# A change to a kernel

A Trainium2 kernel in raw Bass. Each change is traced through the code before it is run; then its result is given, and at the end why.

## The inputs

From the reference program:

~~~python
D_MODEL = 1024
BATCH = 1
SEQ = 512
DEPTH = 2
HEAD_DIM = 64
ROPE_THETA = 500000.0
ROT_DIMS = HEAD_DIM // 4
NORM_EPS = 1e-6
D_FF = 2816
Q_BLOCK = 128
MASK_BIG = 1e30
NSA_HEADS = 8
NSA_KV_GROUPS = 2
NSA_HPG = NSA_HEADS // NSA_KV_GROUPS
CMP_LEN = 32
CMP_STRIDE = 16
CMP_HIDDEN = 2 * HEAD_DIM
SEL_LEN = 64
SEL_TOPN = 16
SEL_LOCAL = 2
WIN_LEN = 512
DIL_HEADS = 8
DIL_PAIRS = ((128, 1), (512, 4), (2048, 16))
MLA_HEADS = 16
MLA_Q_RANK = 256
MLA_KV_RANK = 128
MLA_NOPE = 64
MLA_ROPE = 32
MLA_V = 64
NSA_Q_W = NSA_HEADS * HEAD_DIM
NSA_KV_W = NSA_KV_GROUPS * HEAD_DIM
NSA_GATE_W = 3 * NSA_HEADS
DIL_W = DIL_HEADS * HEAD_DIM
EVEN_IN_SPLITS = (NSA_Q_W,) + (NSA_KV_W,) * 6 + (NSA_GATE_W,) + (DIL_W,) * 3
EVEN_IN_W = sum(EVEN_IN_SPLITS)
EVEN_OUT_W = NSA_Q_W + DIL_W
MLA_IN_W = MLA_Q_RANK + MLA_KV_RANK + MLA_ROPE
N_EVEN = (DEPTH + 1) // 2
N_ODD = DEPTH // 2
CTX_LEN = 256
GRID_W = 64
N_MIXERS = 3
MIXER_POOL = 0
MIXER_ATTN = 1
MIXER_RET = 2
ATTN_HEADS = 8
def setup_inputs(seed=0):
    out = dict(first_inputs(seed))
    for name, value in second_inputs(seed + 1).items():
        if name != "x":
            out[name + "_2"] = value
    return out
def setup_inputs(seed=0):
    import zlib
    import numpy as np
    out = dict(_drawn_inputs(seed))
    spreads = {}
    factors = {'ffn1_norm': 4.299,
     'ffn2_norm': 4.75,
     'mix_norm': 6.912,
     'nsa_cmp_pos_k': 8.0,
     'nsa_cmp_pos_v': 2.686,
     'mla_q_norm': 8.0,
     'mla_kv_norm': 8.0,
     'final_norm': 2.759,
     'ctx_2': 5.181,
     'ada_b_2': 3.743,
     'pool_b_2': 8.0,
     'pool_scale_2': 3.966,
     'attn_q_gain_2': 8.0,
     'attn_k_gain_2': 8.0,
     'ffn_conv_b_2': 32.722}
    for name, (base, spread) in spreads.items():
        noise = np.random.default_rng([zlib.crc32(name.encode()), seed]).standard_normal(out[name].shape)
        drawn = base * np.exp(spread * noise) if base else spread * noise
        out[name] = jnp.asarray(drawn.astype(out[name].dtype))
    for name, factor in factors.items():
        out[name] = (out[name] * factor).astype(out[name].dtype)
    return out
~~~

## The kernel

This version passes the check below. Parts that the changes do not touch are left out, as marked.

~~~python
from contextlib import ExitStack
import concourse.bass as bass
from concourse import mybir
import numpy as np
F32 = mybir.dt.float32
F32R = mybir.dt.float32r
ALU = mybir.AluOpType
ACT = mybir.ActivationFunctionType
AX = mybir.AxisListType
P = 128
D_MODEL = 1024
KT = D_MODEL // P
# ... lines 13 to 16 left out
HD = 64
# ... lines 18 to 21 left out
CHUNK = 1024
EPS = 1e-6
CMP_LEN, CMP_STRIDE = 32, 16
N_CMP = SEQ // CMP_STRIDE - CMP_LEN // CMP_STRIDE + 1
# ... lines 26 to 39 left out
def rotation(rows, cos, sin, heads):
    cos[:], sin[:] = 1.0, 0.0
    for first, half, ang in heads:
# ... lines 43 to 45 left out
        for d in range(half):
            rows[first + half + d, first + d] = -1.0
            rows[first + d, first + half + d] = 1.0
# ... lines 49 to 79 left out
VECTOR_GROUPS = []
# ... lines 81 to 97 left out
        self.sem, self.planned = sem, 0
    def plan(self, n):
        first = self.planned
        self.planned += n
        return first
class Phase:
    def __init__(self, kind, first=0, n=0, half=0, norm=None, stream=None, mod=None, layer=None, wg=None, wu=None, wd=None,
                 xT=None, x_sig=None, T=None, xin=0, units=0, full=False, per_t=0, tab_in=0, work=None, mask=None, dim=0, heads=None,
                 later=(), ada=None):
        self.kind = kind
        self.first, self.n, self.half, self.norm, self.stream, self.mod, self.layer, self.wg = first, n, half, norm, stream, mod, layer, wg
# ... lines 109 to 115 stand in the diff
          "mla_w_ukv", "mla_w_out", "final_norm", "c_2", "ctx_2", "c_ctx_2", "ada_w_2", "ada_b_2", "norm_w_2",
          "pool_w_2", "pool_b_2", "pool_scale_2", "attn_w_qkv_2", "attn_q_gain_2", "attn_k_gain_2", "attn_w_o_2",
          "ffn_w_up_2", "ffn_conv_w_2", "ffn_conv_b_2", "ffn_w_down_2")
def build(nc, w, tables, out):
    ctx = ExitStack()
    with ctx:
# ... lines 122 to 136 left out
        w_raw = sb("w_raw", [P, SLOTS, CHUNK], F32)
        w_hi = sb("w_hi", [P, SLOTS, CHUNK], F32R)
        w_lo = sb("w_lo", [P, SLOTS, CHUNK], F32R)
# ... lines 140 to 149 left out
        ada = sb("ada", [P, 2, 2, 48], F32)
# ... lines 151 to 158 left out
        cond = sb("cond", [P, 2, KT], F32)
# ... lines 160 to 173 left out
        ada_raw = arena("ada_raw", [P, 3, CHUNK], F32, 53248)
        ada_acc = arena("ada_acc", [P, 2, 3 * CHUNK], F32, 65536)
        ada_turned = arena("ada_turned", [P, CHUNK], F32, 53248)
# ... lines 177 to 260 left out
        ada_full = [sem(f"ada_full{i}") for i in range(3)]
        ada_used = sem("ada_used")
# ... lines 263 to 265 left out
        x_done = sem("x_done")
# ... lines 267 to 282 left out
        trc_s = sem("trc_s")
# ... lines 284 to 344 left out
        phases = []
        bank_half = [0]
        def phase(kind, widths, **what):
            ph = Phase(kind, first=len(chunks), n=len(widths), half=bank_half[0], **what)
            ph.before = phases[-1] if phases else None
            chunks.extend(widths)
            phases.append(ph)
# ... lines 352 to 361 left out
        def x_state(stream):
            return {"x": (x_T, x_done, SEQ), "ctx": (ctx_T, c_done, CTX)}[stream]
        def norm_plan(ph, adds=KT - 1):
# ... lines 365 to 369 left out
        def side_plan(mod=None):
            side = Phase("side", mod=mod, xin=c_done.planned)
# ... lines 372 to 376 left out
        def pool_plan(tiles, v, sig, xT, T):
# ... lines 378 to 381 left out
            st.xin, st.pt0 = sig.planned, pt_s.plan(KT)
            sig.plan(KT)
            return st
        def ffn_phase(kind, wg, wu, wd, stream="x", side=None, pooled_sums=False, **what):
            ph = phase(kind, [CHUNK] * (3 * FT + (2 if kind == "conv_ctx" else 0)), wg=wg, wu=wu, wd=wd, stream=stream, **what)
            ph.xT, ph.x_sig, ph.T = x_state(stream)
            ph.xin = ph.x_sig.planned
            ph.hid = hid_ctx if kind == "conv_ctx" else hid
            if side is not None:
                ph.side = side_plan(*side)
            if kind != "conv_ctx":
                norm_plan(ph, KT if pooled_sums else KT - 1)
# ... lines 394 to 400 stand in the diff
            ph.x_sig.plan(KT)
            if kind in ("conv_ffn", "conv_ctx"):
                ph.cv0, ph.cx0 = conv_s.plan(2 * FT), cx_s.plan(2 * FT)
            bank_half[0] ^= 4
# ... lines 405 to 408 left out
        x_done.plan(KT)
# ... lines 410 to 413 left out
        trc_s.plan(len(VECTOR_GROUPS))
# ... lines 415 to 423 left out
        def out_plan(ph, hi, lo):
# ... lines 425 to 428 left out
            x_done.plan(KT)
            bank_half[0] ^= 4
        def even_phase():
            ph = phase("even", [CHUNK] * 8 + [560] * 4 + [CHUNK] * 12 + [CHUNK] * 8, norm=("mix_norm", 0))
            ph.xT, ph.x_sig, ph.T, ph.xin = x_T, x_done, SEQ, x_done.planned
# ... lines 434 to 444 left out
            def pair(f, rows):
                return F_hi(f)[rows, :], F_r[rows, f, :]
            def head(f_q, f_k, side, v, out, need, gate=None):
                rows = slice(HD * side, HD * side + HD)
                return dict(q=pair(f_q, rows), k=pair(f_k, rows), v=v, out=out, gate=gate, need=ph.qk0 + need)
# ... lines 450 to 470 left out
        def mla_phase():
            ph = phase("mla", [832] * 4 + [768] * 4 + [CHUNK] * 2 + [CHUNK] * 8, norm=("mix_norm", 8))
            ph.xT, ph.x_sig, ph.T, ph.xin = x_T, x_done, SEQ, x_done.planned
# ... lines 474 to 485 left out
        def pool_phase():
            ph = phase("pool", [CHUNK] * 2)
            ph.xin = x_done.planned
# ... lines 489 to 491 left out
        for l in range(2):
            ffn_phase("ffn", w["ffn1_w_gate"][l], w["ffn1_w_up"][l], w["ffn1_w_down"][l],
                      norm=("ffn1_norm", 8 * l), ada=(l, 0, 2), side=((), None)[l])
# ... lines 495 to 498 left out
            ffn_phase("ffn", w["ffn2_w_gate"][l], w["ffn2_w_up"][l], w["ffn2_w_down"][l],
                      norm=("ffn2_norm", 8 * l), ada=(l, 3, 2 - l), side=(None, ((0, 1, 1),))[l])
        phases[-1].pool_out = pooled
        def v_at(first, it, step):
            return first if it is None else it * step + first
        def attn_phase():
            ph = phase("attn", [CHUNK] * 16 + [CHUNK] * 8)
            ph.x_sig, ph.xin = x_done, x_done.planned
            ph.ctx = conv_x.side
            ph.ctx.T = CTX
            ph.lat = Phase("lat", xT=x_T, x_sig=x_done, T=SEQ, xin=x_done.planned, mod=(1, 0, 0), half=ph.half)
# ... lines 510 to 533 left out
        prior = phases[-1]
        conv_c = conv_phase(0, "ctx", 1, "conv_ctx")
        conv_c.input = prior.side
        conv_c.xdone0 = x_done.planned
        xs = Phase("x_pool", xin=x_done.planned)
        xs.sq0, xs.sum0, xs.ss0, xs.root0, xs.rstd0 = sq_s.plan(2 * KT), sum_s.plan(2 * KT), ss_s.plan(2), root_s.plan(2), rstd_s.plan(2)
        x_done.plan(KT)
        conv_c.xs = xs
        conv_c.pool = pool_plan(tiles_x, 0, x_done, x_T, SEQ)
        conv_c.mm0 = pool_mm_s.plan(6)
        conv_x = conv_phase(0, "x", 0, side=((1, 0, 1),), pooled_sums=True)
        conv_x.ready = True
        conv_x.ss_bank = conv_x.half
        conv_x.nrm0, conv_x.aff0 = nrm_s.plan(KT), aff_s.plan(KT)
        conv_c.after = conv_x
# ... lines 549 to 551 left out
        ph = phase("store", [])
        ph.xin = x_done.planned
        ph.tv0, ph.vt0 = tv_s.plan(8), vt_s.plan(8)
# ... lines 555 to 583 left out
        def unit_step(k):
            return 7 + 3 * k // 2
        def ctx_down(b, k):
            return b + 2 * FT + 1 + k + (k >= 2)
        for i, ph in enumerate(phases):
# ... lines 589 to 594 stand in the diff
            def load(dst, src, what):
                sp.dma_start(dst, src).then_inc(what.sem, 16)
                what.plan(16)
            def load_rows(name, ap):
                g, row, n = VECTORS[name]
                load(vec_rows[row:row + n, g, :], ap, load_v if g == 0 else load_c)
            def chunk(n, src, it=None, step=0, shape=None):
                s = n % SLOTS
                if it is not None or n >= SLOTS:
                    sp.wait_ge(lo_made.sem, v_at(n - SLOTS + 1, it, step))
# ... lines 605 to 608 left out
                sp.dma_start(dst, src).then_inc(raw_full[s].sem, 16)
# ... lines 610 to 640 left out
            for ph in phases:
# ... lines 642 to 653 left out
                elif ph.kind in ("ffn", "conv_ffn"):
                    wg = ph.wg.rearrange("(k p) f -> p k f", p=P)
                    wu = ph.wu.rearrange("(k p) f -> p k f", p=P)
                    def gate_up(f, it=None):
                        at = bass.ds(v_at(f * P, it, 2 * P), P)
                        chunk(b + 2 * f, wg[:, :, at], it, 4)
# ... lines 660 to 674 stand in the diff
                        gate_up(1, i)
                        if ph.ada is not None:
                            ada_load(1, i)
                            ada_load(2, i)
                    with sp.Fori(9, FT // 2) as i:
                        gate_up(0, i)
                        gate_up(1, i)
                    first = b + 2 * FT
                    with sp.Fori(0, (FT - 2) // 4) as i:
                        for u in range(4):
                            chunk(first + u, ph.wd[bass.ds(i * (4 * P) + u * P, P), :], i, 4)
                    for k in (FT - 2, FT - 1):
                        chunk(first + k, ph.wd[k * P:(k + 1) * P, :])
                elif ph.kind == "even":
                    win = w["ev_w_in"][0].rearrange("(k p) f -> p k f", p=P)
                    for c in range(24):
# ... lines 691 to 693 left out
                        if c == 3:
                            sp.wait_ge(x_done.sem, ph.xin)
                            for dst, name, rows in ((rope[:, 0, :], "rope_cos", P), (rope[:, 1, :], "rope_sin", P),
# ... lines 697 to 702 left out
                                sp.dma_start(dst, tables[0:rows, a:a + width]).then_inc(tab_s.sem, 16)
                    for k in range(4):
                        chunk(b + 24 + k, w["ev_w_out"][0][k * P:(k + 1) * P, :])
                    sp.wait_ge(w_used.sem, b + 24)
                    for kv, name in enumerate(("nsa_cmp_k_w1", "nsa_cmp_v_w1")):
                        src = w[name][0].rearrange("(l d) h -> d l h", d=HD)
                        for g in range(2):
                            sp.dma_start(w1[HD * g:HD * g + HD, kv, :, :], src).then_inc(w1_s.sem, 16)
                    sp.dma_start(w2[:, 0, :], w["nsa_cmp_k_w2"][0]).then_inc(w1_s.sem, 16)
                    sp.dma_start(w2[:, 1, :], w["nsa_cmp_v_w2"][0]).then_inc(w1_s.sem, 16)
                    for k in range(4, KT):
                        chunk(b + 24 + k, w["ev_w_out"][0][k * P:(k + 1) * P, :])
                elif ph.kind == "mla":
# ... lines 716 to 718 left out
                    sp.wait_ge(x_done.sem, ph.xin)
                    for dst, name in ((rope_mla[:, 0, :], "mla_cos"), (rope_mla[:, 1, :], "mla_sin"),
                                      (swap_mla[:, :], "mla_swap"), (mask_mla[:, :], "causal")):
                        a, width = TABLES[name]
                        sp.dma_start(dst, tables[:, a:a + width]).then_inc(tab_s.sem, 16)
# ... lines 724 to 726 left out
                    for c in range(2):
                        chunk(b + 8 + c, w["mla_w_ukv"][0][:, c * CHUNK:(c + 1) * CHUNK])
                    for k in range(KT):
                        chunk(b + 10 + k, w["mla_w_out"][0][k * P:(k + 1) * P, :])
                elif ph.kind == "pool":
                    for c in range(2):
                        chunk(b + c, pool_w[:, 4 * c:4 * c + 4, :])
                elif ph.kind == "attn":
                    src = w["attn_w_qkv_2"][0].rearrange("(k p) f -> p k f", p=P)
                    for c in range(16):
# ... lines 737 to 739 left out
                        if c == 3:
                            sp.wait_ge(x_done.sem, ph.xin)
                            for dst, name in ((grid[:, 0, :], "grid_cos"), (grid[:, 1, :], "grid_sin"),
                                              (swap_att[:, :], "grid_swap"), (zeros[:, :], "zeros")):
                                a, width = TABLES[name]
                                sp.dma_start(dst, tables[:, a:a + width]).then_inc(tab_s.sem, 16)
                    for k in range(KT):
                        chunk(b + 16 + k, w["attn_w_o_2"][0][k * P:(k + 1) * P, :])
                elif ph.kind == "store":
                    dst = out[0].rearrange("(c p) f -> p c f", p=P)
                    for k in range(0, KT, 2):
                        sp.wait_ge(vt_s.sem, ph.vt0 + k + 2)
                        sp.dma_start(dst[:, :, k * P:(k + 2) * P], x_out[:, :, k * P:(k + 2) * P]).then_inc(out_s.sem, 16)
                    sp.wait_ge(out_s.sem, 16 * 4)
        @block.tensor
        def _(pe):
# ... lines 756 to 760 left out
            def w_ready(n, it=None, step=0):
                pe.wait_ge(lo_made.sem, v_at(n + 1, it, step))
            def rows_to_columns(g, bank):
                rows = VECTOR_GROUPS[g]
                nc.tensor.transpose(ps[:, bank, 0:rows], vec_rows[0:rows, g, :], ident[0:rows, 0:rows]).then_inc(tr_s.sem, 1)
# ... lines 766 to 769 left out
            for k in range(KT):
                if k % 4 == 0:
                    pe.wait_ge((load_x, load_y)[k // 4].sem, (load_x, load_y)[k // 4].planned)
                if k >= 4:
                    pe.wait_ge(x_done.sem, k - 3)
# ... lines 775 to 777 left out
            def late_turns():
                pe.wait_ge(load_c.sem, load_c.planned)
                for g in range(1, len(VECTOR_GROUPS)):
                    if g == 4:
                        pe.wait_ge(trc_s.sem, 2)
                    rows_to_columns(g, 5 + (g - 1) % 3)
                for k in range(KT):
                    turn = k + 4
                    if turn - 3 < 4:
                        pe.wait_ge(trc_s.sem, turn - 1)
# ... lines 788 to 888 left out
            def fold_ada(prev, bank, taken=True):
                pe.wait_ge(ada_parts.sem, prev.part0 + 3 * prev.ada[2])
# ... lines 891 to 896 left out
                if taken:
                    pe.wait_ge(trc_s.sem, prev.trc0 + 1)
# ... lines 899 to 913 left out
            for ph in phases:
                b = ph.first
                if ph.kind == "even":
                    half = ph.half
                    for g in range(6):
# ... lines 919 to 922 left out
                        for j in range(4):
# ... lines 924 to 926 left out
                            for kk in range(2):
# ... lines 928 to 930 left out
                                for t in range(3 if g == 2 else 4):
                                    if (g, k) == (0, 0):
                                        pe.wait_ge(x_done.sem, ph.xin - KT + t + 1)
# ... lines 934 to 1012 left out
                elif ph.kind == "mla":
                    half = ph.half
                    for j in range(4):
                        n = b + j
                        w_ready(n)
                        for kk in range(2):
                            k = 2 * j + kk
                            pe.wait_ge(a_lo_s.sem, ph.al0 + k + 1)
                            for t in range(4):
                                at, width = ((0, P), (P, P), (2 * P, P), (320, 96))[t]
                                if k == 0:
                                    pe.wait_ge(x_done.sem, ph.xin - KT + t + 1)
# ... lines 1025 to 1096 left out
                elif ph.kind == "pool":
                    for m in range(KT):
                        if m % 2 == 0:
                            pe.wait_ge(x_done.sem, ph.xin - KT + 5 + m // 2)
# ... lines 1101 to 1105 left out
                elif ph.kind == "attn":
# ... lines 1107 to 1157 left out
                    pe.wait_ge(x_done.sem, ph.xin - KT + 4)
                    for g in range(4):
                        T = CTX if g == 0 else SEQ
                        ready, ready0 = (c_lo_s, ph.ctx.lo0) if g == 0 else (a_lo_s, ph.lat.al0)
# ... lines 1162 to 1167 left out
                        for j in range(4):
                            n = b + 4 * g + j
                            w_ready(n)
                            for kk in range(2):
                                k = 2 * j + kk
                                pe.wait_ge(ready.sem, ready0 + k + 1)
# ... lines 1174 to 1187 left out
                elif ph.kind == "store":
                    for k in range(KT):
                        pe.wait_ge(x_done.sem, ph.xin - KT + k + 1)
                        if k == 0:
                            pe.wait_ge(x_done.sem, ph.xin)
# ... lines 1193 to 1197 left out
                if ph.kind in ("ffn", "conv_ffn", "conv_ctx"):
# ... lines 1199 to 1202 left out
                    def gate_up(f, it=None, peeled=False):
                        for side in range(2):
                            n = b + 2 * f + side
                            w_ready(n, it, 4)
                            s = n % SLOTS
                            bank = ps[:, half + 2 * (f % 2) + side, 0:T]
                            if side == 0 and f >= 2:
                                pe.wait_ge(free.sem, v_at(free0 + per * (f - 1), it, 2 * per))
                            for k in range(KT):
                                if peeled and side == 0:
                                    if ph.kind == "conv_ctx":
                                        pe.wait_ge(c_lo_s.sem, ph.input.lo0 + k + 1)
                                    else:
                                        pe.wait_ge(a_lo_s.sem, ph.al0 + k + 1)
                                last = three(bank, w_hi[:, s, k * P:(k + 1) * P], w_lo[:, s, k * P:(k + 1) * P],
                                             a_hi[:, k, 0:T], a_lo[:, k, 0:T], k == 0, k == KT - 1)
                            last.then_inc(w_used.sem, 1)
                    if ph.kind == "conv_ctx":
                        pe.wait_ge(x_done.sem, ph.xdone0 - KT + 2)
                        gate_up(0, peeled=True)
                        pe.wait_ge(x_done.sem, ph.xdone0 - KT + 4)
                        for f in range(1, FT):
                            gate_up(f)
                            if f == 2:
                                pe.wait_ge(x_done.sem, ph.xdone0)
# ... lines 1228 to 1259 left out
                        pe.wait_ge(trc_s.sem, ph.before.trc0 + 1)
# ... lines 1261 to 1273 left out
                    if ph.kind == "ffn":
                        if ph.pool_out is not None:
                            pe.wait_ge(pt_s.sem, ph.pool_out.pool.pt0 + 2)
# ... lines 1277 to 1294 left out
                    def down(k, it=None, first=False):
                        n = b + 2 * FT + k
                        w_ready(n, it, 4)
                        pe.wait_ge(h_lo_s.sem, v_at(ph.hl0 + k + 1, it, 4))
# ... lines 1299 to 1329 left out
        def split_hi(act, n, it=None, step=0):
# ... lines 1331 to 1333 left out
            act.wait_ge(raw_full[s].sem, v_at(16 * (n // SLOTS + 1), it, 16 * step // SLOTS))
            if it is not None or n >= SLOTS:
                act.wait_ge(w_used.sem, v_at(n - SLOTS + 1, it, step))
# ... lines 1337 to 1342 left out
        def split_lo(dve, n, it=None, step=0):
# ... lines 1344 to 1346 left out
            dve.wait_ge(hi_made.sem, v_at(n + 1, it, step))
# ... lines 1348 to 1356 left out
        def _(act):
            do = nc.scalar.activation
            def gained_input(ph):
                T, x = ph.T, ph.xT
                name, i0 = ph.norm
                for k in range(KT):
                    act.wait_ge(ph.x_sig.sem, ph.xin - KT + k + 1)
# ... lines 1364 to 1366 left out
            def square(ph, k, first=None):
                act.wait_ge(ph.x_sig.sem, ph.xin - KT + k + 1 if first is None else max(first, ph.xin - KT + k + 1))
# ... lines 1369 to 1381 left out
            def side_square(side, k):
                act.wait_ge(c_done.sem, side.xin - KT + k + 1)
# ... lines 1384 to 1396 left out
            def pool_affine(st, k, unit, gain):
# ... lines 1398 to 1401 left out
                do(st.tiles.into[:, k % 2, PAD:PAD + st.T], unit, ACT.Identity, scale=gain,
                   bias=ada[:, l, v, k:k + 1]).then_inc(pi_s.sem, 1)
# ... lines 1404 to 1406 left out
            def pool_result(st, m, t, src):
                v = st.mod[2]
                if m >= 2:
                    act.wait_ge(st.x_sig.sem, st.xin + m - 1)
# ... lines 1411 to 1460 left out
            act.wait_ge(trc_s.sem, 1)
            split_hi(act, 0)
            split_hi(act, 1)
            for ph in phases:
# ... lines 1465 to 1617 left out
                elif ph.kind in ("ffn", "conv_ffn", "conv_ctx"):
# ... lines 1619 to 1646 left out
                    def gated(f, it=None):
                        if ph.kind != "ffn":
                            for side, t in enumerate((t1, t2)):
                                if side == 0 and (f or it is not None):
                                    act.wait_ge(h_s.sem, v_at(ph.h0 + f, it, 2))
                                act.wait_ge(w_used.sem, v_at(b + 2 * f + side + 1, it, 4))
                                do(t[:, 0:T], ps[:, ph.half + 2 * (f % 2) + side, 0:T], ACT.Identity,
                                   scale=conv_column(1, side, f, it), bias=conv_column(3, side, f, it)).then_inc(conv_s.sem, 1)
                                if side == 0:
                                    act.wait_ge(cx_s.sem, v_at(ph.cx0 + 2 * f + 1, it, 4))
                                    do(t1[:, 0:T], t1[:, 0:T], ACT.Silu).then_inc(silu_s.sem, 1)
                        else:
                            act.wait_ge(gate_s.sem, v_at(ph.g0 + f + 1, it, 2))
                            do(t1[:, 0:T], t1[:, 0:T], ACT.Silu).then_inc(silu_s.sem, 1)
                    def hidden_hi(k, it=None):
                        act.wait_ge(h_s.sem, v_at(ph.h0 + k + 1, it, 4))
                        if k or it is not None:
                            act.wait_ge(w_used.sem, v_at(b + 2 * FT + k - 1, it, 4))
# ... lines 1665 to 1667 left out
                    def step(f, it=None):
                        split_hi(act, b + 2 * f + 2, it, 4)
                        split_hi(act, b + 2 * f + 3, it, 4)
                        if f == FT - 1:
                            hidden_hi(0)
                        gated(f, it)
# ... lines 1674 to 1687 left out
                    def x_squares(f):
                        xs = ph.xs
                        for k in (2 * f, 2 * f + 1) if f <= 3 else ():
                            act.wait_ge(x_done.sem, xs.xin - KT + k + 1)
# ... lines 1692 to 1750 left out
                    if ph is phases[0]:
                        for v, name in enumerate(("c_2", "c_ctx_2")):
                            do(cond[:, v, :], vec(name, 0, KT), ACT.Silu).then_inc(cond_s.sem, 1)
# ... lines 1754 to 1784 left out
        def _(dve):
# ... lines 1786 to 1854 left out
            def take_ada(prev, bank):
# ... lines 1856 to 1859 left out
                v.tensor_tensor(ada[:, l, 0:n, 8 * g0:8 * g0 + 24], ps[:, bank, 0:24 * n].rearrange("p (c j) -> p c j", c=n), bias,
                                ALU.add).then_inc(trc_s.sem, 1)
            def inverse_root(ph):
                if ph.before is not None and ph.before.ada is not None:
                    take_ada(ph.before, (ph.half + 5) % 8)
                    l, g0, _ = ph.before.ada
                    if (l, g0) == (0, 3):
                        dve.wait_ge(trc_s.sem, ph.before.trc0 + 1)
# ... lines 1868 to 1871 left out
                        v.tensor_tensor(pool_ab[:, :, 0, :], ada[:, 0, :, 16:24], gain, ALU.mult).then_inc(md_s.sem, 1)
# ... lines 1873 to 1875 left out
                    if (l, g0) == (1, 0):
                        dve.wait_ge(trc_s.sem, ph.before.trc0 + 1)
# ... lines 1878 to 1887 left out
            def attention(at, split0=0):
# ... lines 1889 to 1931 left out
                for u in range(at.units):
                    more = u + 1 < at.units
                    for j in range(0, per_t, 2):
# ... lines 1935 to 1938 left out
                        elif more:
# ... lines 1940 to 1945 left out
            def rest_out(ph, n0):
# ... lines 1947 to 1963 left out
                for m in range(KT):
# ... lines 1965 to 1969 left out
                    if ph.kind == "attn":
                        v.scalar_tensor_tensor(x_T[:, m, :], src, ada[:, 1, 0, 16 + m:17 + m], x_T[:, m, :], ALU.mult, ALU.add)\
                         .then_inc(x_done.sem, 1)
                    else:
                        v.tensor_tensor(x_T[:, m, :], src, x_T[:, m, :], ALU.add).then_inc(x_done.sem, 1)
                    if ph.next is not None and m >= 1:
                        gained_tile(ph.next, m - 1)
            own(v.memset(ones[:, :], 1.0))
            own(v.memset(eps[:, 0:1], EPS))
            own(v.memset(eps[:, 1:2], EPS * EPS))
            dve.wait_ge(load_x.sem, load_x.planned)
# ... lines 1981 to 1990 stand in the diff
                v.tensor_copy(cols[:, g, 0:rows], ps[:, bank, 0:rows]).then_inc(trc_s.sem, 1)
            for k in range(KT):
                dve.wait_ge(tr_s.sem, k + 1)
                v.tensor_copy(x_T[:, k, :], ps[:, 4 + k % 4, :]).then_inc(x_done.sem, 1)
# ... lines 1995 to 2003 left out
            for ph in phases:
                b = ph.first
                if ph.kind == "even":
# ... lines 2007 to 2046 left out
                    for g in range(2):
                        rows, n = slice(HD * g, HD * g + HD), slice(32 * g, 32 * g + N_CMP)
                        dve.wait_ge(ca_s.sem, ph.ca0 + 5 + g)
                        last = v.tensor_tensor(kc_lo[rows, n], ps[rows, g, 0:N_CMP], kc_hi[rows, n].bitcast(F32), ALU.subtract)
                    last.then_inc(cd_s.sem, 1)
                    dve.wait_ge(cm_s.sem, ph.cm0 + 9)
                    for c in range(4):
                        rows = slice(32 * c, 32 * c + 32)
                        last = v.tensor_copy(vc[rows, :, c * HD:(c + 1) * HD], ps[rows, 2, 0:P].rearrange("p (g d) -> p g d", g=2))
# ... lines 2056 to 2210 left out
                elif ph.kind in ("ffn", "conv_ffn", "conv_ctx"):
                    T, x, half = ph.T, ph.xT, ph.half
                    if ph.kind == "ffn":
# ... lines 2214 to 2218 left out
                        if ph.pool_out is not None:
                            st = ph.pool_out.pool
# ... lines 2221 to 2224 left out
                    else:
                        if ph.kind == "conv_ffn" and not ph.ready:
# ... lines 2227 to 2231 left out
                    def conv_column(j, side, f, it):
                        at = 2 * P + (ph.layer * 3 + j) * 2 * FT + side * FT + f
                        return cols[:, :, :].rearrange("p a b -> p (a b)")[:, bass.ds(v_at(at, it, 2), 1)]
                    def convolved(f, it):
                        for side, (t, mid, mid0) in enumerate(((t1, gate_s, ph.g0), (t2, up_s, ph.u0))):
                            src = ps[:, half + 2 * (f % 2) + side, :]
                            dve.wait_ge(conv_s.sem, v_at(ph.cv0 + 2 * f + side + 1, it, 4))
                            v.scalar_tensor_tensor(t[:, 1:T], src[:, 0:T - 1], conv_column(0, side, f, it), t[:, 1:T],
                                                   ALU.mult, ALU.add).then_inc(mid.sem, 1)
                            dve.wait_ge(mid.sem, v_at(mid0 + f + 1, it, 2))
                            v.scalar_tensor_tensor(t[:, 0:T - 1], src[:, 1:T], conv_column(2, side, f, it), t[:, 0:T - 1],
                                                   ALU.mult, ALU.add).then_inc(cx_s.sem, 1)
                    def scaled(f, it):
                        f2 = half + 2 * (f % 2)
                        if f or it is not None:
                            dve.wait_ge(h_s.sem, v_at(ph.h0 + f, it, 2))
                        dve.wait_ge(w_used.sem, v_at(b + 2 * f + 1, it, 4))
                        v.tensor_tensor(t1[:, 0:T], ps[:, f2, 0:T], rstd[:, 0:T], ALU.mult).then_inc(gate_s.sem, 1)
                        dve.wait_ge(w_used.sem, v_at(b + 2 * f + 2, it, 4))
                        v.tensor_tensor(t2[:, 0:T], ps[:, f2 + 1, 0:T], rstd[:, 0:T], ALU.mult).then_inc(up_s.sem, 1)
                        dve.wait_ge(up_s.sem, v_at(ph.u0 + f + 1, it, 2))
                    def gated(f, it=None):
                        if ph.kind == "ffn":
                            scaled(f, it)
                        else:
                            convolved(f, it)
                            dve.wait_ge(cx_s.sem, v_at(ph.cx0 + 2 * f + 2, it, 4))
                        dve.wait_ge(silu_s.sem, v_at(ph.silu0 + f + 1, it, 2))
                        if it is None:
                            v.tensor_tensor(ph.hid[:, f, 0:T], t1[:, 0:T], t2[:, 0:T], ALU.mult).then_inc(h_s.sem, 1)
                        else:
                            v.tensor_tensor(hid[:, bass.ds(it * 2 + f, 1), 0:T], t1[:, 0:T].unsqueeze(1), t2[:, 0:T].unsqueeze(1),
                                            ALU.mult).then_inc(h_s.sem, 1)
                    def hidden_lo(k, it=None):
                        dve.wait_ge(h_hi_s.sem, v_at(ph.hh0 + k + 1, it, 4))
# ... lines 2267 to 2269 left out
                        else:
                            v.tensor_tensor(hs_lo[:, k % 2, 0:T].unsqueeze(1), hid[:, bass.ds(it * 4 + k, 1), 0:T],
                                            hs_hi[:, k % 2, 0:T].bitcast(F32).unsqueeze(1), ALU.subtract).then_inc(h_lo_s.sem, 1)
                    def step(f, it=None):
                        split_lo(dve, b + 2 * f + 2, it, 4)
                        split_lo(dve, b + 2 * f + 3, it, 4)
                        if f == FT - 1:
                            hidden_lo(0)
# ... lines 2278 to 2286 stand in the diff
                        t, src = ctx_t(f, side), ps[:, half + 2 * (f % 2) + side, :]
                        mid, mid0 = ((gate_s, ph.g0), (up_s, ph.u0))[side]
                        dve.wait_ge(conv_s.sem, ph.cv0 + 2 * f + side + 1)
                        v.scalar_tensor_tensor(t[:, 1:CTX], src[:, 0:CTX - 1], conv_column(0, side, f, None), t[:, 1:CTX],
# ... lines 2291 to 2306 left out
                    def x_rescale(k):
                        dve.wait_ge(pool_unit_s.sem, ph.pool.unit0 + k + 1)
                        v.scalar_tensor_tensor(x_T[:, k, :], x_T[:, k, :], vec("final_norm", k), x_rstd[:, 1, :],
                                               ALU.mult, ALU.mult).then_inc(x_done.sem, 1)
                    def x_add(m):
                        dve.wait_ge(pt_s.sem, ph.pool.pt0 + m + 1)
                        v.tensor_tensor(x_T[:, m, :], x_T[:, m, :], (t1, t2)[m % 2][:, :], ALU.add).then_inc(x_done.sem, 1)
                    if ph.kind == "conv_ctx":
                        st, nx = ph.pool, ph.after
                        for f in range(FT):
# ... lines 2317 to 2320 left out
                            if f == 3:
                                take_ada(ph.before, (half + 6) % 8)
                                dve.wait_ge(trc_s.sem, ph.before.trc0 + 1)
# ... lines 2324 to 2351 left out
                        for k in range(FT):
# ... lines 2353 to 2356 left out
                            elif k < FT - 2:
# ... lines 2358 to 2371 left out
                        for m in range(KT):
# ... lines 2373 to 2376 left out
                            v.scalar_tensor_tensor(ctx_T[:, m, :], ps[:, half + m // 2, CTX * (m % 2):CTX * (m % 2) + CTX],
                                                   ada[:, 0, 1, 40 + m:41 + m], ctx_T[:, m, :], ALU.mult, ALU.add).then_inc(c_done.sem, 1)
                        continue
                    gated(0)
                    if ph is phases[0]:
                        late_takes()
# ... lines 2383 to 2391 stand in the diff
                        step(2, i)
                        if ph.ada is not None:
                            ada_row(1, i)
                            ada_row(2, i)
                    with dve.Fori(8, (FT - 2) // 2) as i:
                        step(1, i)
                        step(2, i)
                    step(FT - 1)
                    def ada_turns(i):
                        if i >= ph.ada[2] * 3:
                            return
# ... lines 2403 to 2409 stand in the diff
                                        AX.X, ALU.add).then_inc(ada_parts.sem, 1)
                    if ph.side is not None:
                        side_inverse(ph.side)
                    beneath = ph.side is not None and ph.side.mod is not None
                    if ph.ada is not None or beneath:
                        for u in range(FT - 2):
# ... lines 2416 to 2421 left out
                            if ph.ada is not None and u % 3 == 2:
                                ada_turns(u // 3)
                    else:
                        with dve.Fori(0, (FT - 2) // 4) as i:
# ... lines 2426 to 2431 left out
                    for m in range(KT):
# ... lines 2433 to 2436 left out
                        gain = 0.5 if ph.kind == "ffn" else ada[:, ph.layer, ph.mod[2], 40 + m:41 + m]
                        v.scalar_tensor_tensor(x[:, m, :], ps[:, (half + 4 + m) % 8, 0:T], gain, x[:, m, :],
                                               ALU.mult, ALU.add).then_inc(ph.x_sig.sem, 1)
                        if ph.next is not None and m >= 1:
                            gained_tile(ph.next, m - 1)
        @block.gpsimd
        def _(pool):
# ... lines 2444 to 2479 left out
            def side_squares(side):
                for k in range(KT):
                    pool.wait_ge(c_sq_s.sem, side.sq0 + k + 1)
                    if k == 0:
                        g.tensor_copy(spare(2), spare(0)).then_inc(c_sum_s.sem, 1)
                    else:
                        pool.wait_ge(c_sum_s.sem, side.sum0 + k)
                        g.tensor_tensor(spare(2), spare(2), spare(k % 2), ALU.add).then_inc(c_sum_s.sem, 1)
            for ph in phases:
                if ph.kind in ("ffn", "conv_ffn"):
                    if ph.side is not None:
                        side_squares(ph.side)
                elif ph.kind == "conv_ctx":
                    xs = ph.xs
                    for at in range(2 * KT):
                        k, i = divmod(at, 2)
                        pool.wait_ge(sq_s.sem, xs.sq0 + at + 1)
# ... lines 2497 to 2503 left out
                elif ph.kind == "attn":
# ... lines 2505 to 2510 left out
                elif ph.kind == "even":
# ... lines 2512 to 2515 left out
                elif ph.kind == "mla":
# ... lines 2517 to 2549 left out
~~~

## The check

Each version is built for the chip and then run in the instruction-level simulator with its race detector on. The run must end, and the outputs must be finite and agree with the reference within bounds. A version can fail by a data race, a semaphore race, a deadlock, NaN or inf, wrong values, a read of memory that it has not written, or a refusal by the build. The simulator fills memory that was never written with NaN and refuses most reads of bytes that still belong to an earlier tile.

## Change 1, to the kernel above

~~~diff
--- before.py
+++ after.py
@@ -109,7 +109,7 @@
         self.wu, self.wd, self.xT, self.x_sig, self.T, self.xin, self.units, self.full = wu, wd, xT, x_sig, T, xin, units, full
         self.per_t, self.tab_in, self.work, self.mask, self.dim, self.heads, self.later = per_t, tab_in, work, mask, dim, heads, later
         self.ada, self.before = ada, None
-        self.side, self.pool, self.pool_out, self.ready, self.next = None, None, None, False, None
+        self.side, self.pool, self.pool_out, self.ready, self.next, self.last_ada = None, None, None, False, None, None
 INPUTS = ("x", "ffn1_norm", "ffn1_w_gate", "ffn1_w_up", "ffn1_w_down", "ffn2_norm", "ffn2_w_gate", "ffn2_w_up",
           "ffn2_w_down", "mix_norm", "ev_w_in", "ev_w_out", "nsa_cmp_pos_k", "nsa_cmp_pos_v", "nsa_cmp_k_w1",
           "nsa_cmp_k_w2", "nsa_cmp_v_w1", "nsa_cmp_v_w2", "mla_w_in", "mla_q_norm", "mla_kv_norm", "mla_w_uq",
@@ -394,7 +394,7 @@
             ph.g0, ph.u0, ph.silu0 = gate_s.plan(FT), up_s.plan(FT), silu_s.plan(FT)
             ph.h0, ph.hh0, ph.hl0 = h_s.plan(FT), h_hi_s.plan(FT), h_lo_s.plan(FT)
             if ph.ada is not None:
-                ph.used0, ph.full0 = ada_used.plan(27), ada_full[0].plan(16 * 8)
+                ph.used0, ph.full0 = ada_used.plan(24), ada_full[0].plan(16 * 8)
                 ph.turn0, ph.part0 = ada_turn.plan(3 * ph.ada[2]), ada_parts.plan(3 * ph.ada[2])
                 ph.sum0_ada, ph.trc0 = ada_sum.plan(1), trc_s.plan(1)
             ph.d0 = down_s.plan(KT - 1)
@@ -589,6 +589,9 @@
             following = [x for x in phases[i + 1:] if x.kind != "pool"][:1]
             ph.next = following[0] if following and following[0].kind in ("ffn", "even", "mla") else None
         phases[-1].next = None
+        modulating = [ph for ph in phases if ph.ada is not None]
+        for ph, last_ada in zip(modulating[1:], modulating):
+            ph.last_ada = last_ada
         block = ctx.enter_context(nc.Block())
         @block.sync
         def _(sp):
@@ -660,15 +663,24 @@
                         chunk(b + 2 * f + 1, wu[:, :, at], it, 4)
                     def ada_load(u, i):
                         l, g0, _ = ph.ada
-                        sp.wait_ge(ada_used.sem, v_at(ph.used0 + u + 1 - 3, i, 3))
-                        rows = w["ada_w_2"][l].rearrange("(k p) f -> p k f", p=P)[:, bass.ds(v_at(-1, i, 1), 1), :]
+                        if i is not None:
+                            sp.wait_ge(ada_used.sem, v_at(ph.used0 + u + 1 - 6, i, 3))
+                        elif u == 0 and ph is not phases[0]:
+                            sp.wait_ge(trc_s.sem, ph.last_ada.trc0 + 1)
+                        rows = w["ada_w_2"][l].rearrange("(k p) f -> p k f", p=P)[:, bass.ds(0 if i is None else v_at(-1, i, 1), 1), :]
                         at = (g0 + u) * CHUNK
                         sp.dma_start(ada_raw[:, u, :].unsqueeze(1), rows[:, :, at:at + CHUNK]).then_inc(ada_full[u].sem, 16)
                     for f in range(2):
                         gate_up(f)
                     if ph is phases[0]:
                         late_loads()
-                    with sp.Fori(1, 9) as i:
+                    gate_up(2)
+                    gate_up(3)
+                    if ph.ada is not None:
+                        ada_load(0, None)
+                        ada_load(1, None)
+                        ada_load(2, None)
+                    with sp.Fori(2, 9) as i:
                         gate_up(0, i)
                         if ph.ada is not None:
                             ada_load(0, i)
@@ -1981,10 +1993,6 @@
             own(v.tensor_tensor(fold[:, :], ident[:, 0:32], ident[:, 32:64], ALU.add))
             own(v.tensor_tensor(fold[:, :], fold[:, :], ident[:, 64:96], ALU.add))
             own(v.tensor_tensor(fold[:, :], fold[:, :], ident[:, 96:128], ALU.add))
-            def clear_ada(n):
-                for u in range(3):
-                    v.memset(ada_acc[:, 0:n, u * CHUNK:(u + 1) * CHUNK], 0.0).then_inc(ada_used.sem, 1)
-            clear_ada(2)
             def take_columns(g, n, bank):
                 dve.wait_ge(tr_s.sem, n)
                 rows = VECTOR_GROUPS[g]
@@ -2278,9 +2286,13 @@
                         gated(f, it)
                     def ada_row(u, it):
                         dve.wait_ge(ada_full[u].sem, v_at(ph.full0 + 16, it, 16))
-                        dve.wait_ge(ada_used.sem, v_at(ph.used0 + u + 1, it, 3))
+                        if it is not None:
+                            dve.wait_ge(ada_used.sem, v_at(ph.used0 + u + 1 - 3, it, 3))
                         for c in range(ph.ada[2]):
                             acc = ada_acc[:, c, u * CHUNK:(u + 1) * CHUNK]
+                            if it is None:
+                                last = v.tensor_scalar(acc, ada_raw[:, u, :], cond[:, c, 0:1], None, ALU.mult)
+                                continue
                             last = v.scalar_tensor_tensor(acc, ada_raw[:, u, :], cond[:, c, bass.ds(it, 1)], acc, ALU.mult, ALU.add)
                         last.then_inc(ada_used.sem, 1)
                     def ctx_taps(f, side):
@@ -2383,9 +2395,14 @@
                         dve.wait_ge(cond_s.sem, 2)
                         own(v.tensor_tensor(x_scale[:, :], vec("final_norm", 0, KT), vec("final_norm", 0, KT), ALU.mult))
                         own(v.tensor_scalar(x_scale[:, :], x_scale[:, :], EPS, None, ALU.add))
-                    elif ph.ada is not None:
-                        clear_ada(ph.ada[2])
-                    with dve.Fori(0, 8) as i:
+                    step(1)
+                    if ph.ada is not None:
+                        ada_row(0, None)
+                    step(2)
+                    if ph.ada is not None:
+                        ada_row(1, None)
+                        ada_row(2, None)
+                    with dve.Fori(1, 8) as i:
                         step(1, i)
                         if ph.ada is not None:
                             ada_row(0, i)
@@ -2403,7 +2420,7 @@
                         c, u = divmod(i, 3)
                         if i:
                             dve.wait_ge(ada_parts.sem, ph.part0 + i)
-                        dve.wait_ge(ada_used.sem, ph.used0 + 27)
+                        dve.wait_ge(ada_used.sem, ph.used0 + 24)
                         v.transpose(ada_turned[:, :], ada_acc[:, c, u * CHUNK:(u + 1) * CHUNK]).then_inc(ada_turn.sem, 1)
                         dve.wait_ge(ada_turn.sem, ph.turn0 + i + 1)
                         v.tensor_reduce(ada_part[:, c, 32 * u:32 * u + 32], ada_turned[:, :].rearrange("p (b q) -> p b q", q=32),
~~~

### Trace

1. The hunks in order.
 - `Phase` gains a `last_ada` attribute.
 - `ada_used.plan(27)` becomes `plan(24)`.
 - After the phases are built, each modulating phase after the first points at the one before it.
 - SP: `ada_load` takes `i=None`, with a `trc_s` wait for later phases and `-6` in place of `-3`. `gate_up(2)`, `gate_up(3)` and three loads are peeled, and the loop becomes `Fori(2, 9)`.
 - DVE: `clear_ada` and its call are removed.
 - `ada_row` takes `it=None`, writing `ada_acc` by `tensor_scalar`; looped waits get `-3`.
 - The per-phase clear is removed, trip 0 is peeled, and the loop becomes `Fori(1, 8)`.
 - `ada_turns` waits for `used0 + 24`.

2. Count of `ada_used`. The three increments of `clear_ada` are gone. Peeled `ada_row(0..2, None)` raises it by 3 and trips 1 to 7 by 21, giving 24. `used0` is therefore 0, 24, 48, 72 over the four modulating phases. `ada_turns` waits for `used0 + 24`, the last row's increment. Plan and increments agree.

3. SP waits against DVE increments. `v_at(ph.used0 + u + 1 - 6, i, 3)`:
 - i=2 gives used0+u+1, which is row u of the peeled trip;
 - i=5 gives used0+u+10, row u of trip 3;
 - i=8 gives used0+u+19, row u of trip 6.
 The load at i brings row block i-1, and the DVE trip before it (i-2) was the last reader of that `ada_raw` slot. The slot is free whenever it is refilled.

4. DVE waits. `ada_full[u]` at `full0 + 16` for `None`, then `full0 + 16 + 16*it`: trip 1 waits for full0+32, trip 7 for full0+128, matching one peeled plus seven looped DMAs of 16. Each `ada_full[u]` has one DMA in flight, since load i=2 waits for row 0, which itself waited for the first 16. The Trainium skill's DMA page warns of two DMAs in flight sharing one semaphore; that does not arise here.

5. Read after write on `ada_acc`. Trip 1 waits for used0+u+1-3+3 = used0+u+1, row u of the peeled trip, so the accumulate reads finished data. Trip 7 waits for used0+u+19, trip 6's row. For two columns only the last instruction increments. The Vector queue is strict FIFO by the skill's PSUM page, while the Vector page says a DRAIN does not make a same-engine read safe. The wait on the later column's completion comes after the earlier column too, so both accumulators are covered.

6. Is `ada_acc` written before it is read, with the memset gone? `tensor_scalar(acc, ada_raw[:, u, :], cond[:, c, 0:1], None, ALU.mult)` covers all CHUNK columns of each u and each c below `ada[2]`. The last phase has `ada[2] = 1` and `ada_turns` stops at `ada[2] * 3`, so column 1 is not read there. The operand form matches existing `tensor_scalar(..., EPS, None, ALU.add)`, and a [P,1] fp32 pointer scalar is legal. Value: 0 + raw·cond equals raw·cond. `cond` is ready because `dve.wait_ge(cond_s.sem, 2)` stands before `step(1)` in phase 0.

7. Peeled chunks. The old i=1 trip gave `gate_up(0, 1)`, chunks b+4 and b+5 at column 2P, and `gate_up(1, 1)`, chunks b+6 and b+7 at 3P. `gate_up(2)` and `gate_up(3)` give the same. i=2 then starts at b+8, and i=8 ends at b+35, before `Fori(9, 11)`. DVE: `step(1)` splits b+4, b+5; `step(2)` splits b+6, b+7; trip 1 starts at b+8. The last peeled or looped trip, 7, is followed by `Fori(8, 10)`. `hid[:, f]` static for f=1,2 equals the old trip 0. Non-modulating conv phases follow the same static path through `conv_column`, already used by `gated(0)`.

8. Deadlock? The three loads now queue behind chunk b+7. Loop strides of 4 with a static `s = n % SLOTS` need SLOTS to divide 4. With 4, chunk b+7 waits for the split of b+3; with 2, for the split of b+5 in `step(1)`. Both precede `ada_row(0, None)` on DVE. In the loop, i=2 chunk loads precede what DVE trip 1 needs, in the old interleaving. No cycle here.

9. The `trc_s` wait. Could SP stall on a fold that needs SP? For ffn1 of layer 1 the preceding phase is itself modulating, so its `take_ada` belongs to `inverse_root` of the current phase. That call's site is left out; normalisation must precede `scaled(0)`, since `rstd` is used there. By then b..b+7 need nothing later from SP. For the other two, the fold is taken in "even" or "mla". `trc_s` is raised by DVE only, and the targets come from its plan. No second producer meets the wait.

10. `ada_raw` and `ada_turned` both start at 53248, and slot 0 is exactly `ada_turned`. Does the early load overwrite a transpose not yet reduced? `fold_ada` waits for `ada_parts` at part0 + 3·ada[2], then `take_ada` raises `trc_s`. All reduces are therefore done before the load. Old `ada_raw` rows were consumed before used0+24, earlier still.

11. The riskier question: for ffn2 the `trc_s` value is reached inside "even" or "mla". May the DMA then overwrite arena tenants of that phase at 53248 to 65536? Formerly the load waited for the clear, after `gated(0)` of the ffn. The tenants' lines are left out. On SP the peeled loads follow chunk b+7, whose `lo_made` wait needs at least the split of b+3. `split_lo` waits for `hi_made`, and `split_hi` of b+3 waits for `w_used` at b+4-SLOTS, which is at least b: every chunk of the mixer phase has been used by PE, its output projection included. Attention operands feeding that projection are dead by then, and DVE's own earlier work precedes that split on its FIFO. The order closes for tenants that feed the projection.

12. Phase 0 has no wait for the load beyond the chunks. Formerly it waited for an early memset; now it stands behind the split of b+3 at least, which comes later. `ada_acc`'s first write also moves later in every phase, after `gated(2)` for u=1,2 and `gated(1)` for u=0. Nothing is exposed.

13. Weighing. Counts, slots and values agree. The riskiest new access is the peeled `ada_raw` DMA in ffn2, since its `trc_s` wait alone would be too early; `sp.wait_ge(lo_made.sem, ...)` of chunk b+7 closes it. A remaining doubt is an unprinted arena reader not followed by the projection; that would be a data race. The forecast is a pass.

Verdict before the run: it passes the check (chance of passing: 86 in 100).

### Result

The version passed the check. It also gave the right result on a Trainium2 chip.

## Why change 1 passed

A near version failed with a semaphore race:

~~~text
SemaphoreRace: DVE (I-17644) increments semaphore 114:ada_used from 30 to 31 and is not ordered after SP (I-21618)'s wait for it >= 29, which can be met by Pool (I-21249) (incremented it to 29) and also by this update: on hardware the wait may pass after either.
~~~

From that version to this one (the hunks that bear on the fault; 4 others are left out):

~~~diff
--- before.py
+++ after.py
@@ -395,5 +395,5 @@
             ph.h0, ph.hh0, ph.hl0 = h_s.plan(FT), h_hi_s.plan(FT), h_lo_s.plan(FT)
             if ph.ada is not None:
-                ph.used0, ph.full0 = ada_used.plan(27), ada_full[0].plan(16 * 8)
+                ph.used0, ph.full0 = ada_used.plan(24), ada_full[0].plan(16 * 8)
                 ph.turn0, ph.part0 = ada_turn.plan(3 * ph.ada[2]), ada_parts.plan(3 * ph.ada[2])
                 ph.sum0_ada, ph.trc0 = ada_sum.plan(1), trc_s.plan(1)
@@ -661,6 +664,9 @@
                     def ada_load(u, i):
                         l, g0, _ = ph.ada
-                        sp.wait_ge(ada_used.sem, v_at(ph.used0 + u + 1 - 3, i, 3))
-                        rows = w["ada_w_2"][l].rearrange("(k p) f -> p k f", p=P)[:, bass.ds(v_at(-1, i, 1), 1), :]
+                        if i is not None:
+                            sp.wait_ge(ada_used.sem, v_at(ph.used0 + u + 1 - 6, i, 3))
+                        elif u == 0 and ph is not phases[0]:
+                            sp.wait_ge(trc_s.sem, ph.last_ada.trc0 + 1)
+                        rows = w["ada_w_2"][l].rearrange("(k p) f -> p k f", p=P)[:, bass.ds(0 if i is None else v_at(-1, i, 1), 1), :]
                         at = (g0 + u) * CHUNK
                         sp.dma_start(ada_raw[:, u, :].unsqueeze(1), rows[:, :, at:at + CHUNK]).then_inc(ada_full[u].sem, 16)
@@ -2275,7 +2287,11 @@
                     def ada_row(u, it):
                         dve.wait_ge(ada_full[u].sem, v_at(ph.full0 + 16, it, 16))
-                        dve.wait_ge(ada_used.sem, v_at(ph.used0 + u + 1, it, 3))
+                        if it is not None:
+                            dve.wait_ge(ada_used.sem, v_at(ph.used0 + u + 1 - 3, it, 3))
                         for c in range(ph.ada[2]):
                             acc = ada_acc[:, c, u * CHUNK:(u + 1) * CHUNK]
+                            if it is None:
+                                last = v.tensor_scalar(acc, ada_raw[:, u, :], cond[:, c, 0:1], None, ALU.mult)
+                                continue
                             last = v.scalar_tensor_tensor(acc, ada_raw[:, u, :], cond[:, c, bass.ds(it, 1)], acc, ALU.mult, ALU.add)
                         last.then_inc(ada_used.sem, 1)
@@ -2380,5 +2396,12 @@
                         own(v.tensor_tensor(x_scale[:, :], vec("final_norm", 0, KT), vec("final_norm", 0, KT), ALU.mult))
                         own(v.tensor_scalar(x_scale[:, :], x_scale[:, :], EPS, None, ALU.add))
-                    with dve.Fori(0, 8) as i:
+                    step(1)
+                    if ph.ada is not None:
+                        ada_row(0, None)
+                    step(2)
+                    if ph.ada is not None:
+                        ada_row(1, None)
+                        ada_row(2, None)
+                    with dve.Fori(1, 8) as i:
                         step(1, i)
                         if ph.ada is not None:
@@ -2482,9 +2505,4 @@
             for ph in phases:
                 if ph.kind in ("ffn", "conv_ffn"):
-                    if ph.ada is not None:
-                        if ph is not phases[0]:
-                            pool.wait_ge(x_done.sem, ph.xin)
-                        for u in range(3):
-                            g.memset(ada_acc[:, 0:ph.ada[2], u * CHUNK:(u + 1) * CHUNK], 0.0).then_inc(ada_used.sem, 1)
                     if ph.side is not None:
                         side_squares(ph.side)
~~~

The change could most easily have broken in the count on `ada_used`, which both frees `ada_raw` and orders `ada_acc`. It holds because every increment now comes from `ada_row` on DVE, through `last.then_inc(ada_used.sem, 1)`, in row order. SP's `used0 + u + 1 - 6` at i=2 is used0+u+1, which only row u of the peeled trip reaches. The peeled `v.tensor_scalar(acc, ada_raw[:, u, :], cond[:, c, 0:1], None, ALU.mult)` writes all of `acc`, so no clear is needed.

In the near version Pool's memsets also incremented `ada_used`. With 27 per phase, the second modulating phase starts at 27. Pool brings it to 28, 29 and 30, and DVE row 0 to 31. SP's wait for 29 is the u=1 load at i=1. DVE row 0 waited only for 28, so on hardware its update could supply the 29 before Pool's second memset finished. The rule is the message's: a wait must not be meetable by an increment that it did not count and that is ordered neither after the wait nor after the increments it counted. Removing Pool's memsets and the wait on them ends this.

The kernel before the change also had clears, but `clear_ada` ran on DVE, the engine of the other increments. The new early load is held by `sp.wait_ge(trc_s.sem, ph.last_ada.trc0 + 1)` and the chunk waits.

The trace in hindsight. Steps 2 and 3 decided it: 3 + 21 = 24 increments per phase, and SP's values 1, 10 and 19 above used0+u at i=2, 5 and 8 recount correctly. Step 6 closed the loss of the memset. The trace never states outright that `ada_used` has one incrementing engine, which is the property the near version lacked; its counts imply it. Steps 9 and 11 rested partly on left-out lines: where `inverse_root` is called, which tenants share the arena, and the splits of the first chunks. The pass settles the doubt about an unprinted arena reader for the simulator; the chip run gave the right result.

To carry over. When a clear is replaced by a first-trip overwrite, recount the semaphore per phase and check that each increment a wait does not count is ordered after the wait or after the increments it counts. If the clear moves to another engine instead, check whether its increments and the consumer's can satisfy the same wait without such an order.
